# A change to a kernel

A Trainium2 kernel in Tile. Each change is traced through the code before it is run; then its result is given, and at the end why.

## The inputs

From the reference program:

~~~python
D_MODEL = 1024
BATCH = 1
SEQ = 2048
DEPTH = 1
GRID_W = 64
CTX_LEN = 256
HEAD_DIM = 64
ATTN_WIDTH = D_MODEL // 2
N_Q_HEADS = ATTN_WIDTH // HEAD_DIM
N_KV_HEADS = N_Q_HEADS // 4
Q_PER_KV = N_Q_HEADS // N_KV_HEADS
KV_WIDTH = N_KV_HEADS * HEAD_DIM
WINDOW = 128
BLOCK = 128
ROPE_BASE = 10000.0
RWKV_WIDTH = D_MODEL // 2
RWKV_HEAD_DIM = 64
RWKV_HEADS = RWKV_WIDTH // RWKV_HEAD_DIM
DECAY_LORA = 32
ICLR_LORA = 32
GATE_LORA = 96
RWKV_IN_WIDTH = 3 * RWKV_WIDTH + DECAY_LORA + ICLR_LORA + GATE_LORA
SHORT_CONV = 3
N_BRANCHES = 2
IN_WIDTH = ATTN_WIDTH + 2 * KV_WIDTH + RWKV_IN_WIDTH + N_BRANCHES * D_MODEL
D_FF = 4 * D_MODEL
N_MOD = 6
NORM_EPS = 1e-6
LNX_EPS = 1e-5 * RWKV_HEAD_DIM
IN_SPLITS = [ATTN_WIDTH, ATTN_WIDTH + KV_WIDTH, ATTN_WIDTH + 2 * KV_WIDTH,
             ATTN_WIDTH + 2 * KV_WIDTH + RWKV_IN_WIDTH]
kernel_name = "hybrid_gqa_rwkv7_dit_block"
_drawn_inputs = setup_inputs
def setup_inputs(seed: int = 0) -> dict:
    key = jax.random.key(seed)
    ks = iter(jax.random.split(key, 32))
    def nrm(shape, s):
        return jax.random.normal(next(ks), shape, jnp.float32) * s
    D = D_MODEL
    L = DEPTH
    conv_base = jnp.asarray([0.25, 1.0, 0.25], jnp.float32)[None, :, None]
    return {
        "x": nrm((BATCH, SEQ, D), 1.0),
        "c": nrm((BATCH, D), 1.0),
        "ctx": nrm((BATCH, CTX_LEN, D), 1.0),
        "c_ctx": nrm((D,), 1.0),
        "w_ada": nrm((L, D, N_MOD * D), 0.5 * D ** -0.5),
        "b_ada": nrm((L, N_MOD * D), 0.02),
        "norm1_g": 1.0 + nrm((L, D), 0.05),
        "w_in": nrm((L, D, IN_WIDTH), D ** -0.5),
        "sink": nrm((L, N_Q_HEADS), 0.5),
        "conv_w": conv_base + nrm((L, SHORT_CONV, RWKV_IN_WIDTH), 0.05),
        "decay_w0": nrm((L, 2, RWKV_WIDTH), 0.5),
        "decay_w2": nrm((L, 2, DECAY_LORA, RWKV_WIDTH), DECAY_LORA ** -0.5),
        "iclr_a0": nrm((L, 2, RWKV_WIDTH), 0.5),
        "iclr_a2": nrm((L, 2, ICLR_LORA, RWKV_WIDTH), ICLR_LORA ** -0.5),
        "gate_g2": nrm((L, GATE_LORA, RWKV_WIDTH), GATE_LORA ** -0.5),
        "k_k": 1.0 + nrm((L, RWKV_WIDTH), 0.1),
        "k_a": 1.0 + nrm((L, RWKV_WIDTH), 0.1),
        "r_k": nrm((L, RWKV_HEADS, RWKV_HEAD_DIM), 0.1),
        "lnx_w": 1.0 + nrm((L, RWKV_WIDTH), 0.05),
        "lnx_b": nrm((L, RWKV_WIDTH), 0.02),
        "w_branch_attn": nrm((L, ATTN_WIDTH, D), ATTN_WIDTH ** -0.5),
        "w_branch_rwkv": nrm((L, RWKV_WIDTH, D), RWKV_WIDTH ** -0.5),
        "w_out": nrm((L, D, D), D ** -0.5),
        "norm2_g": 1.0 + nrm((L, D), 0.05),
        "w_mlp_up": nrm((L, D, D_FF), D ** -0.5),
        "w_mlp_down": nrm((L, D_FF, D), D_FF ** -0.5),
        "norm_f_g": 1.0 + nrm((D,), 0.05),
    }
def setup_inputs(seed=0):
    import zlib
    import numpy as np
    out = dict(_drawn_inputs(seed))
    spreads = {}
    factors = {'ctx': 5.159,
     'norm1_g': 3.713,
     'sink': 8.0,
     'decay_w0': 3.491,
     'decay_w2': 3.727,
     'k_k': 200.0,
     'k_a': 3.036,
     'lnx_w': 64.0,
     'lnx_b': 200.0,
     'norm2_g': 8.0}
    for name, (base, spread) in spreads.items():
        noise = np.random.default_rng([zlib.crc32(name.encode()), seed]).standard_normal(out[name].shape)
        drawn = base * np.exp(spread * noise) if base else spread * noise
        out[name] = jnp.asarray(drawn.astype(out[name].dtype))
    for name, factor in factors.items():
        out[name] = (out[name] * factor).astype(out[name].dtype)
    return out
~~~

## The kernel

This version passes the check below. Parts that the changes do not touch are left out, as marked.

~~~python
from contextlib import ExitStack
import concourse.bass as bass
import concourse.tile as tile
from concourse import mybir
from concourse._compat import with_exitstack
F32 = mybir.dt.float32
F32R = mybir.dt.float32r
BF16 = mybir.dt.bfloat16
AF = mybir.ActivationFunctionType
ALU = mybir.AluOpType
AX = mybir.AxisListType
PSUM = bass.MemoryType.PSUM
DRAM = bass.MemoryType.DRAM
P = 128
D = 1024
KC = D // P
SEQ = 2048
CTX = 256
T = CTX + SEQ
H = 8
NP = 4
C = 64
NCH = T // C
W = 256
NW = T // W
CW = W // C
# ... lines 27 to 32 left out
C_MA, C_LB, C_DL, C_KS, C_ZERO, N_CC = 0, 128, 256, 260, 262, 263
GL8R, GBL = 1024, 256
THIRDS = (((0, 256), (256, 512)), ((1280, 384), (768, 512)), ((1664, 384), (2048, 256)))
@with_exitstack
def tile_hybrid_block(ctx: ExitStack, tc: tile.TileContext, io: dict, out: bass.AP, dbg=None, stop=99):
    nc = tc.nc
    act, dve, pool, pe, sp = nc.scalar, nc.vector, nc.gpsimd, nc.tensor, nc.sync
    dram = ctx.enter_context(tc.tile_pool(name="dram", bufs=1, space=DRAM))
    u_d = dram.tile([14, P, T], F32, name="u_d")
    q_d = dram.tile([NP, P, SEQ], F32, name="q_d")
    k_d = dram.tile([P, T], F32, name="k_d")
    g_d = dram.tile([16, P, SEQ], F32, name="g_d")
    h_d = dram.tile([P, KC, GL8R], F32, name="h_d")
    ka_d = dram.tile([2, NCH, P, NP, C], F32, name="ka_d")
    rho_d = dram.tile([2, NCH, P, NP, C], F32, name="rho_d")
    v_d = dram.tile([2, T, 2, NP, C], F32, name="v_d")
# ... lines 49 to 54 stand in the diff
    pp = const.tile([P, N_PP], F32, name="pp")
    sp.dma_start(out=pp, in_=io["pp"])
    ident = const.tile([P, P], F32, name="ident")
    sp.dma_start(out=ident, in_=io["ident"])
    expo = const.tile([P, 16], F32, name="expo")
    pool.memset(expo, -0.5)
    p12 = ExitStack()
    keep = p12.enter_context(tc.tile_pool(name="keep", bufs=1))
    cc = keep.tile([P, N_CC], F32, name="cc")
    sp.dma_start(out=cc, in_=io["cc"])
# ... lines 65 to 79 left out
    dve.tensor_scalar(out=kaa, in0=col(O_KA, 4), scalar1=-0.5, scalar2=1.0, op0=ALU.mult, op1=ALU.add)
# ... lines 81 to 85 left out
    sp.dma_start(out=cin, in_=io["cT"])
    act.activation(sil, cin, AF.Tanh, scale=0.5)
    dve.scalar_tensor_tensor(out=sil, in0=sil, scalar=1.0, in1=cin, op0=ALU.add, op1=ALU.mult)
    dve.tensor_scalar(out=sil, in0=sil, scalar1=0.5, scalar2=None, op0=ALU.mult)
    w_ada = io["w_ada"].rearrange("(k p) n -> p k n", p=P)
    silr = keep.tile([P, KC, 16, 2], F32, name="silr")
    dve.tensor_copy(silr, sil.unsqueeze(2).broadcast_to([P, KC, 16, 2]))
    def ada_rows(ps, k, wt, n):
        for q in range(4):
            pe.matmul(ps[32 * q:32 * q + 32, :n], silr[:, k], wt[:, q * n:(q + 1) * n], start=True, stop=True,
# ... lines 96 to 102 stand in the diff
        xs = []
        for t in range(t0, t0 + n, P):
            x = xpool.tile([P, D], F32, name="x")
            sp.dma_start(out=x, in_=io["ctx"][t:t + P] if t < CTX else io["x"][t - CTX:t - CTX + P])
# ... lines 107 to 113 stand in the diff
            sp.dma_start(out=wt, in_=w_ada[:, k, 0:2 * D])
            ps = adaps.tile([P, 512], F32, name="mod_ps")
            ada_rows(ps, k, wt, 512)
            if k == 0:
                dve.tensor_copy(rows, ps)
            else:
                dve.tensor_tensor(out=rows, in0=ps, in1=rows, op=ALU.add)
        ps = adaps.tile([P, 4, P], F32, name="mod_ps")
        for j in range(4):
            pe.transpose(ps[:, j], rows[:, j * P:(j + 1) * P], ident)
        for q in range(4):
            dve.tensor_tensor(out=mod1[:, q // 2, q % 2 * 4:q % 2 * 4 + 4], in0=ps[:, :, 32 * q:32 * q + 2],
                              in1=col(O_B + 4 * q, 4).unsqueeze(2).broadcast_to([P, 4, 2]), op=ALU.add)
        dve.scalar_tensor_tensor(out=mod1[:, 1], in0=mod1[:, 1], scalar=1.0,
                                 in1=col(O_G1, KC).unsqueeze(2).broadcast_to([P, KC, 2]),
# ... lines 129 to 134 stand in the diff
    def rstd_of(pl, x, tag, ss=None, sqtag=None, sqbufs=1):
        sq = pl.tile([P, D], BF16, name=f"sq_{tag}", tag=sqtag or f"sq_{tag}", bufs=sqbufs)
        if ss is None:
            ss = pl.tile([P, 1], F32, name=f"ss_{tag}")
            act.activation(sq, x, AF.Square, accum_out=ss)
        pool.tensor_scalar(out=ss, in0=ss, scalar1=1.0 / D, scalar2=1e-6, op0=ALU.mult, op1=ALU.add)
        pool.tensor_tensor(out=ss, in0=ss, in1=expo[:, 0:1], op=ALU.pow)
        return ss
    def split_w(pl, src, n, tag, hb, lb):
        lo = pl.tile([P, n], F32R, name=f"lo_{tag}", bufs=lb)
        hi = pl.tile([P, n], F32R, name=f"hi_{tag}", bufs=hb)
        return hi, lo
    def norm_block(t0, n, tag):
        hi = hpool.tile([P, KC, n], F32R, name=f"hh_{t0}", tag=f"hh{tag}")
        lo = hpool.tile([P, KC, n], F32R, name=f"hl_{t0}", tag=f"hl{tag}")
# ... lines 150 to 170 left out
    def load_w(kind, c0, m):
        lo = wpool.tile([P, KC, P], F32R, name="w_lo")
        hi = wpool.tile([P, KC, P], F32R, name="w_hi")
        raw = wpool.tile([P, KC, P], F32, name="w_raw", bufs=2)
# ... lines 175 to 189 left out
    def rope(ps, t0, n, dst):
        l0 = t0 - CTX
        cs = epool.tile([P, 2, 512], F32, name="cs", bufs=1)
        sp.dma_start(out=cs[:, :, :n], in_=io["rope"][:, :, l0:l0 + n])
# ... lines 194 to 203 left out
    def project(blocks, hs, gs):
        for kind, g, c0, m in gs:
            wh, wl = load_w(kind, c0, m)
# ... lines 207 to 240 left out
    def constants():
        c1 = prep.tile([P, N_C1], F32, name="c1")
        sp.dma_start(out=c1, in_=io["c1"])
        lora = []
        for nm in ("decay_w2", "iclr_a2"):
            wr = prep.tile([96, 2, 512], F32R, name=f"{nm}_r")
            raw = wpool.tile([P, KC, P], F32, name="lraw", tag="w_raw", bufs=2)
            raw = raw[:96].rearrange("p (d a) n -> p d (a n)", d=2)
# ... lines 249 to 254 left out
    def conv(dst, src, g, m, tmp_tag):
        o = O_CONV + 3 * g
        n = dst.shape[-1]
        act.activation(dst, src[:, 1:1 + n], AF.Copy, scale=pp[:m, o + 1:o + 2])
        dve.scalar_tensor_tensor(out=dst, in0=src[:, 0:n], scalar=pp[:m, o:o + 1], in1=dst, op0=ALU.mult, op1=ALU.add)
        dve.scalar_tensor_tensor(out=dst, in0=src[:, 2:2 + n], scalar=pp[:m, o + 2:o + 3], in1=dst,
                                 op0=ALU.mult, op1=ALU.add)
    def halo(t0):
        lo = t0 == 0 or t0 == CTX
        hi = t0 + W == CTX or t0 + W == T
        return lo, hi
    def span(dst, t0):
        zl, zr = halo(t0)
        a, b = (1 if zl else 0), (W + 1 if zr else W + 2)
        if zl:
            pool.memset(dst[:, :, 0:1], 0.0)
        if zr:
            pool.memset(dst[:, :, W + 1:W + 2], 0.0)
        return slice(a, b), slice(t0 - 1 + a, t0 - 1 + b)
# ... lines 274 to 277 left out
    def prepare(t0):
# ... lines 279 to 281 left out
        ul = prep.tile([96, 3, W + 2], F32, name="ul")
        nl = 2 if isc else 3
        to, fr = span(ul[:, :nl], t0)
        for j in range(3):
            sp.dma_start(out=ul[32 * j:32 * j + 32, :2, to], in_=u_d[12, 0:64, fr].rearrange("(j p) t -> p j t", j=2))
        if not isc:
            sp.dma_start(out=ul[:, 2, to], in_=u_d[13, 0:96, fr])
        xw = []
        lw = prep.tile([96, W], F32, name="lw")
        for j in range(2):
            conv(lw, ul[:, j], 12 + j, 96, "lw")
            if j == 0:
                act.activation(lw, lw, AF.Tanh)
            x = prep.tile([96, W], F32R, name=f"xlr{j}")
            act.activation(x, lw, AF.Copy)
            dve.tensor_tensor(out=x[32:64], in0=lw[32:64], in1=x[32:64].bitcast(F32), op=ALU.subtract)
            xw.append(x)
        if not isc:
            sg = prep.tile([96, W], F32, name="sg")
            conv(sg, ul[:, 2], 14, 96, "sg")
            act.activation(sg, sg, AF.Tanh, scale=0.5)
            dve.tensor_scalar(out=sg, in0=sg, scalar1=0.5, scalar2=0.5, op0=ALU.mult, op1=ALU.add)
            sp.dma_start(out=sg_d[:, l0:l0 + W], in_=sg)
# ... lines 305 to 322 stand in the diff
                pe.transpose(vp[:, p].rearrange("t h c -> t (h c)"), rkv[p][:, 2, i * P:(i + 1) * P], ident)
            vt = prep.tile([P, 2, NP, C], F32, name="vt", bufs=2)
            act.activation(vt.rearrange("t h a c -> t a h c"), vp, AF.Copy)
# ... lines 326 to 339 stand in the diff
            for p in (2 * cpl, 2 * cpl + 1):
                nb = prp.tile([P, W], F32, name="nb_ps", tag="prp")
                pe.matmul(nb, c1[:H, C_SEL + p * P:C_SEL + (p + 1) * P], snt, start=True, stop=True)
                kk = prep.tile([P, W], F32, name="kk", bufs=3)
                dve.scalar_tensor_tensor(out=kk, in0=rkv[p][:, 1], scalar=hkk[:, p:p + 1], in1=nb, op0=ALU.mult,
                                         op1=ALU.mult)
                nkk.append(kk)
                kss.append(prep.tile([P, W], F32, name="ks", bufs=3))
            for d in range(2):
                o = (lambda a: a) if d == 0 else rv
                ka = prep.tile([P, CW, 2, C], F32, name="ka", bufs=2)
                rho = prep.tile([P, CW, 2, C], F32, name="rho", bufs=2)
                bk = prep.tile([P, CW, 2, 2, C], F32, name="bk", bufs=2)
                for e in range(2):
                    p = 2 * cpl + e
                    i = d * NP + p
                    r, k, v = rkv[p][:, 0], rkv[p][:, 1], rkv[p][:, 2]
                    kk, ks = nkk[e], kss[e]
                    zz = prp.tile([P, 2, W], F32, name="zz_ps", tag="prp")
                    for j in range(2):
                        pe.matmul(zz[:, j], lora[j][:, d, p * P:(p + 1) * P], xw[j], start=True, stop=True)
                    lam = prep.tile([P, W], F32, name="lam", bufs=2)
                    act.activation(ch(lam), o(ch(zz[:, 0])), AF.Tanh, scale=0.5, bias=hw0[:, i:i + 1])
                    ta = prep.tile([P, W], F32, name="ta", bufs=2)
# ... lines 364 to 387 left out
                pr = slice(2 * cpl, 2 * cpl + 2)
# ... lines 389 to 404 left out
    def norms(blocks):
        return [norm_block(t0, n, "a" if i == 0 else "b") for i, (t0, n) in enumerate(blocks)]
    hs = norms(THIRDS[0])
    for i, wins in enumerate(ready):
        project(THIRDS[i], hs, groups[:20])
        late = [(b, h) for b, h in zip(THIRDS[i], hs) if b[0] >= CTX + GL8R]
        if i + 1 < len(THIRDS):
            project(*zip(*late), groups[20:]) if late else None
        if i + 1 < len(THIRDS):
            hs = norms(THIRDS[i + 1])
        if i == 0:
            c1, lora = constants()
        for w in wins:
            prepare(w * W)
    project(THIRDS[-1], hs, groups[20:])
    p1.close()
    dump("u", u_d[:12]); dump("q", q_d); dump("kT", k_d); dump("vtok", vtok)
    dump("kap", ka_d); dump("rho", rho_d); dump("vv", v_d); dump("bk", bk_d); dump("bon", bon_d)
    dump("pc", pc); dump("sg", sg_d)
    if stop <= 1:
        p12.close()
        return
# ... lines 427 to 433 stand in the diff
    gtp = p2.enter_context(tc.tile_pool(name="gtp", bufs=1, space=PSUM, reuse_waits="tile"))
    oup = p2.enter_context(tc.tile_pool(name="oup", bufs=1, space=PSUM, reuse_waits="tile"))
    atp = p2.enter_context(tc.tile_pool(name="atp", bufs=2, space=PSUM, reuse_waits="tile"))
    WS = 2
    NWIN = NCH // WS
    NU = 2 * WS * NP
    NCC = CTX // C
    order = [list(range(NCH)), list(range(NCC - 1, -1, -1)) + list(range(NCH - 1, NCC - 1, -1))]
    hh = (slice(0, C), slice(C, P))
    strict = cc[:, C_MA:C_MA + C].unsqueeze(1).broadcast_to([P, NP, C])
    incl = cc[:, C_MA + C:C_MA + P].unsqueeze(1).broadcast_to([P, NP, C])
    def place(step, d):
        return (step % WS * 2 + d) * NP
    def bank(pl, name, tag):
        return pl.tile([P, 512], F32, name=name, tag=tag)
    def gram(ga, step, d):
        c = order[d][step]
        u0 = place(step, d)
        ka = rp.tile([P, NP, C], F32, name="kg")
        sp.dma_start(out=ka, in_=ka_d[d, c])
        bk = rp.tile([P, NP, P], F32, name="bkg")
        sp.dma_start(out=bk, in_=bk_d[d, c])
        g = bank(grp, "g", "gr").rearrange("p (a b) -> p a b", b=C)
        for p in range(NP):
            for r in hh:
                pe.matmul(g[r, p], bk[r, p, 0:C], ka[r, p], start=True, stop=True)
        dve.tensor_tensor(out=ga[:, u0:u0 + NP], in0=g[:, 0:NP], in1=strict, op=ALU.mult)
    def inverse(gl):
        au = rp.tile([P, 32, 32], F32, name="au", bufs=1)
        for qd in range(4):
            r = slice(qd * 32, qd * 32 + 32)
            o = qd % 2 * 32
            src = gl[r, :, o:o + 32].rearrange("p u t -> p t u")
            dve.transpose(out=au[r].rearrange("p t (e u) -> p t e u", e=2),
                          in_=src.unsqueeze(2).broadcast_to([32, 32, 2, NU]))
        tn = rp.tile([P, 16, 32], F32, name="tn", bufs=1)
        sp.dma_start(out=tn, in_=io["eye"])
# ... lines 471 to 516 left out
    def before(s):
        d, c = s.d, s.c
        s.ka = rp.tile([P, 2, NP, C], F32, name="ka", bufs=3)
        s.rho = rp.tile([P, NP, C], F32, name="rho", bufs=3)
        bk = rp.tile([P, NP, 2, C], F32, name="bks")
        src = bk_d[d, c].rearrange("p a (b t) -> p a b t", b=2)
        vs = v_d[d, c * C:(c + 1) * C]
        for h, r in enumerate(hh):
            sp.dma_start(out=s.ka[r, h], in_=ka_d[d, c, r])
        sp.dma_start(out=s.rho, in_=rho_d[d, c])
        sp.dma_start(out=bk[0:C], in_=src[0:C])
        for a in range(2):
            sp.dma_start(out=bk[C:P, :, 1 - a], in_=src[C:P, :, a])
        for h in range(2):
            sp.dma_start(out=s.w[hh[1 - h], :, h].rearrange("t u a c -> t u (a c)"),
                         in_=vs[:, h].rearrange("t a c -> t (a c)").unsqueeze(1).broadcast_to([C, 2, NP * C]))
        bh = rp.tile([P, NP, P], F32, name="bh", bufs=1)
        pool.tensor_tensor(out=bh, in0=bk.rearrange("p a b t -> p a (b t)"),
                           in1=pc[:, d, :, c:c + 1].broadcast_to([P, NP, P]), op=ALU.mult)
        tb = bank(auxp, "tb", "aux").rearrange("p (a b) -> p a b", a=NP)
        for p in range(NP):
            pe.transpose(tb[:, p], bh[:, p], ident)
        s.bt = rp.tile([P, NP, P], F32, name="bt", bufs=3)
        act.activation(s.bt, tb, AF.Copy)
        s.bm = rp.tile([P, 2, NP, C], F32, name="bm", bufs=3)
# ... lines 542 to 550 stand in the diff
        d, c, w = s.d, s.c, s.w
        xp = rp.tile([P, NP, C], F32, name="xp")
        for h, r in enumerate(hh):
            pool.tensor_tensor(out=xp[r], in0=w[r, 1, h], in1=pc[r, d, :, c:c + 1].broadcast_to([C, NP, C]), op=ALU.mult)
        cp = chp.tile([P, 2, NP, C], F32, name=f"ch{d}")
        for p in range(NP):
            for h, r in enumerate(hh):
                pe.matmul(cp[r, 0, p], s.ka[:, h, p], w[:, 1, h, p], start=True, stop=True)
        g = rp.tile([P, NP, C], F32, name="g")
        dve.tensor_copy(g, cp[:, 0])
        for p in range(NP):
            for r in hh:
                pe.matmul(cp[r, 0, p], st[r, s.u + p], g[r, p], start=True, stop=True)
        act.activation(w[0:C, 0, 0], cp[0:C, 0], AF.Copy)
        dve.tensor_copy(w[C:P, 0, 1], cp[C:P, 0])
        if nxt is not None:
            for p in range(NP):
                for h, r in enumerate(hh):
                    pe.matmul(cp[r, 0, p], s.bt[:, p, r], w[:, 0, h, p], start=True, stop=True)
            for h, r in enumerate(hh):
                dve.tensor_tensor(out=nxt.w[r, 1, h], in0=xp[r], in1=cp[r, 0], op=ALU.add)
# ... lines 572 to 590 left out
        sp.dma_start(out=y_d[lc], in_=ysb)
# ... lines 592 to 597 left out
    NB = SEQ // P
    nsink = ap_.tile([P, H], F32, name="nsink")
    sinkb = ap_.tile([P, H], F32, name="sinkb")
    sp.dma_start(out=sinkb, in_=io["sink"].partition_broadcast(P))
# ... lines 602 to 607 left out
    sp.dma_start(out=am, in_=io["amask"])
# ... lines 609 to 613 left out
    HB = NB // 4
# ... lines 615 to 619 left out
    def key_span(n):
        q = n // HB * HB
        return max(q - 1, 0), min(q + HB + 1, NB)
    def load_k(at, t0, n):
        for g in range(2):
            for o in range(0, n, 512):
                m = min(512, n - o)
                raw = ap_.tile([P, 512], F32, name="kraw", tag="pT", bufs=3)
# ... lines 628 to 640 left out
    def attention(n):
# ... lines 642 to 651 left out
        lo = max(n - 1, 0)
        hi = min(n + 2, NB)
# ... lines 654 to 691 left out
        ts = ap_.tile([P, 2, NP, P], F32, name="ts", bufs=1)
# ... lines 693 to 719 left out
        sp.dma_start(out=ya_d[:, :, n * P:(n + 1) * P].rearrange("a p t -> p a t"), in_=ob)
    def ada2(m):
# ... lines 722 to 732 left out
        ps = bank(atp, "adt", "at")
        for j in range(2):
            pe.transpose(ps[:, j * P:(j + 1) * P], rows[:, j * P:(j + 1) * P], ident)
        for j in range(2):
            dve.tensor_tensor(out=mod2[:, m, j:KC:2], in0=ps[:, j * P:(j + 1) * P:32],
                              in1=pp[:, O_B + 16 + m * KC + j:O_B + 16 + (m + 1) * KC:2], op=ALU.add)
        yield
    def load_gw(c0):
        lo = gap.tile([P, KC, P], F32R, name="gw_lo", bufs=2)
        hi = gap.tile([P, KC, P], F32R, name="gw_hi", bufs=2)
        raw = gap.tile([P, KC, P], F32, name="gw_raw", bufs=2)
        sp.dma_start(out=raw, in_=w_in[:, :, c0:c0 + P])
        act.activation(hi, raw, AF.Copy)
        pool.tensor_tensor(out=lo, in0=raw, in1=hi.bitcast(F32), op=ALU.subtract)
        return hi, lo
    def load_h(t0):
        hi = gap.tile([P, KC, GBL], F32R, name="gh")
        lo = gap.tile([P, KC, GBL], F32R, name="gl")
        for k in range(0, KC, 2):
            raw = gap.tile([P, 2, GBL], F32, name="graw", bufs=2)
            sp.dma_start(out=raw, in_=h_d[:, k:k + 2, t0:t0 + GBL])
            act.activation(hi[:, k:k + 2], raw, AF.Copy)
            pool.tensor_tensor(out=lo[:, k:k + 2], in0=raw, in1=hi[:, k:k + 2].bitcast(F32), op=ALU.subtract)
        return hi, lo
    def gate(t0, g, hi, lo):
        wh, wl = load_gw(groups[20 + g][2])
        ps = bank(gtp, "gt", "gt")
        gemm(ps, wh, wl, hi, lo, P, GBL)
# ... lines 761 to 766 stand in the diff
    cur = [open_step(0, d) for d in range(2)]
    for d in range(2):
        for h, r in enumerate(hh):
            pool.memset(cur[d].w[r, 1, h], 0.0)
        before(cur[d])
# ... lines 772 to 777 stand in the diff
                nxt = open_step(step + 1, d) if step + 1 < NCH else None
                chain(sts[w], cur[d], nxt)
                cur[d] = nxt
                if nxt is not None:
# ... lines 782 to 798 stand in the diff
    if stop <= 2:
        return
    x1_d = dram.tile([SEQ, D], F32, name="x1_d")
    h2_d = dram.tile([SEQ // P, P, KC, P], F32, name="h2_d")
    TB = 512
    dve.scalar_tensor_tensor(out=mod2[:, 2], in0=mod2[:, 2], scalar=1.0, in1=col(O_G2, KC), op0=ALU.add, op1=ALU.mult)
    late = ctx.enter_context(tc.tile_pool(name="late", bufs=1, reuse_waits="tile"))
    gate2 = late.tile([P, D], F32, name="gate2")
    p3 = ExitStack()
    mo = p3.enter_context(tc.tile_pool(name="mo", bufs=1, reuse_waits="tile"))
    mw = p3.enter_context(tc.tile_pool(name="mw", bufs=1, reuse_waits="tile"))
    mb = p3.enter_context(tc.tile_pool(name="mb", bufs=2, reuse_waits="tile"))
    mp = p3.enter_context(tc.tile_pool(name="mp", bufs=2, reuse_waits="tile"))
    mpb = p3.enter_context(tc.tile_pool(name="mpb", bufs=3, space=PSUM, reuse_waits="tile"))
    mtr = p3.enter_context(tc.tile_pool(name="mtr", bufs=2, space=PSUM, reuse_waits="tile"))
    mps = p3.enter_context(tc.tile_pool(name="mps", bufs=2, space=PSUM, reuse_waits="tile"))
    mt2 = p3.enter_context(tc.tile_pool(name="mt2", bufs=1, space=PSUM, reuse_waits="tile"))
    g2 = mb.tile([96, 512], F32, name="g2", bufs=1)
    sp.dma_start(out=g2, in_=io["gate_g2"])
# ... lines 818 to 837 stand in the diff
        yT = mp.tile([P, NP, TB], F32, name="yT", bufs=1)
        for i in range(TB // C):
            sp.dma_start(out=yT[:, :, i * C:(i + 1) * C], in_=y_d[t0 // C + i])
        yn = []
        for i in range(TB // P):
            ps = mtr.tile([P, 512], F32, name="mt")
            for p in range(NP):
                pe.transpose(ps[:, p * P:(p + 1) * P], yT[:, p, i * P:(i + 1) * P], ident)
            y3 = ps.rearrange("p (h c) -> p h c", c=C)
            s1 = mp.tile([P, 2, H], F32, name="s1")
            dve.tensor_reduce(out=s1[:, 0], in_=y3, axis=AX.X, op=ALU.add)
            dve.tensor_scalar(out=s1[:, 0], in0=s1[:, 0], scalar1=-1.0 / C, scalar2=None, op0=ALU.mult)
            yc = mp.tile([P, H, C], F32, name="yc", bufs=4)
            dve.tensor_tensor(out=yc, in0=y3, in1=s1[:, 0].unsqueeze(2).broadcast_to([P, H, C]), op=ALU.add)
            sq = mp.tile([P, H, C], F32, name="ysq", bufs=1)
            act.activation(sq, yc, AF.Square)
            dve.tensor_reduce(out=s1[:, 1], in_=sq, axis=AX.X, op=ALU.add)
            pool.tensor_scalar(out=s1[:, 1], in0=s1[:, 1], scalar1=1.0 / C, scalar2=1e-5 * C, op0=ALU.mult, op1=ALU.add)
            pool.tensor_tensor(out=s1[:, 1], in0=s1[:, 1], in1=expo[:, :H], op=ALU.pow)
            pool.tensor_tensor(out=yc, in0=yc, in1=s1[:, 1].unsqueeze(2).broadcast_to([P, H, C]), op=ALU.mult)
            yn.append(yc.rearrange("p h c -> p (h c)"))
        sgt = mp.tile([96, TB], F32, name="sgt", bufs=1)
        sp.dma_start(out=sgt, in_=sg_d[:, t0:t0 + TB])
        yh = mp.tile([P, NP, TB], F32R, name="yr_h", bufs=1)
        yl = mp.tile([P, NP, TB], F32R, name="yr_l", bufs=1)
        for p in range(NP):
            ps = mtr.tile([P, 512], F32, name="mt")
            for i in range(TB // P):
                pe.transpose(ps[:, i * P:(i + 1) * P], yn[i][:, p * P:(p + 1) * P], ident)
            yw = mp.tile([P, TB], F32, name="yw")
            act.activation(yw, ps, AF.Identity, scale=col(O_LW + p), bias=col(O_LB + p))
            bt = mp.tile([P, TB], F32, name="btile")
            sp.dma_start(out=bt, in_=bon_d[p, :, t0:t0 + TB])
            pool.tensor_tensor(out=yw, in0=yw, in1=bt, op=ALU.add)
            gp = mtr.tile([P, 512], F32, name="mt")
            pe.matmul(gp, g2[:, p * P:(p + 1) * P], sgt, start=True, stop=True)
# ... lines 874 to 886 stand in the diff
        for kh in range(2):
            ps = mt2.tile([P, 4, P], F32, name="mt2")
            hf = mw.tile([P, 4, P], F32, name="h2f", tag="wt", bufs=2)
            for k in range(4):
                pe.transpose(ps[:, k], x[:, (kh * 4 + k) * P:(kh * 4 + k + 1) * P], ident)
            for k in range(4):
                sc, bi = mod2[:, 2, kh * 4 + k:kh * 4 + k + 1], mod2[:, 1, kh * 4 + k:kh * 4 + k + 1]
                if k % 2:
                    act.activation(hf[:, k], ps[:, k], AF.Identity, scale=sc, bias=bi)
                else:
                    dve.tensor_scalar(out=hf[:, k], in0=ps[:, k], scalar1=sc, scalar2=bi, op0=ALU.mult, op1=ALU.add)
            sp.dma_start(out=h2_d[i, :, kh * 4:kh * 4 + 4], in_=hf)
    wo_h = mo.tile([P, KC, D], F32R, name="wo_h")
    wo_l = mo.tile([P, KC, D], F32R, name="wo_l")
    def merge_weights():
# ... lines 902 to 904 left out
        for m, half, dst in ((0, 0.5, gate1), (3, 1.0, (gate2[:, 0:512], gate2[:, 512:D]))):
            for hf in range(2):
                ps = mtr.tile([P, 512], F32, name="mt")
                for k in range(4):
                    dg = mw.tile([P, P], F32, name="dg", tag="x1t", bufs=2)
                    dve.tensor_scalar(out=dg, in0=ident, scalar1=mod2[:, m, hf * 4 + k:hf * 4 + k + 1],
                                      scalar2=half, op0=ALU.mult, op1=ALU.mult)
                    pe.matmul(ps[:, k * P:(k + 1) * P], ones, dg, start=True, stop=True)
                dve.tensor_copy(dst[hf], ps)
        w_out = io["w_out"].rearrange("(k p) n -> p k n", p=P)
        for k in range(KC):
            raw = mw.tile([P, D], F32, name="x1t", bufs=2)
            sp.dma_start(out=raw, in_=w_out[:, k])
            for hf in range(2):
                cs = slice(hf * 512, (hf + 1) * 512)
                dve.tensor_tensor(out=raw[:, cs], in0=raw[:, cs], in1=gate1[hf], op=ALU.mult)
# ... lines 921 to 949 stand in the diff
            for hf in range(2):
                cs = slice(hf * 512, (hf + 1) * 512)
                ps = mps.tile([P, 512], F32, name="mm")
                for k in range(KC):
                    lh, ll = mh[:, k, i * P:(i + 1) * P], ml[:, k, i * P:(i + 1) * P]
                    pe.matmul(ps, lh, wo_h[:, k, cs], start=(k == 0), stop=False)
                    pe.matmul(ps, lh, wo_l[:, k, cs], start=False, stop=False)
                    pe.matmul(ps, ll, wo_h[:, k, cs], start=False, stop=(k == KC - 1))
                dve.tensor_tensor(out=x[:, cs], in0=ps, in1=x[:, cs], op=ALU.add)
            sp.dma_start(out=x1_d[t0 + i * P:t0 + (i + 1) * P], in_=x)
            second_norm(x, tb * (TB // P) + i)
    p3.close()
# ... lines 962 to 964 left out
    p4 = ExitStack()
    hp = p4.enter_context(tc.tile_pool(name="h2", bufs=1, reuse_waits="tile"))
    fd = p4.enter_context(tc.tile_pool(name="fd", bufs=4, reuse_waits="tile"))
    fx = p4.enter_context(tc.tile_pool(name="fx", bufs=1, reuse_waits="tile"))
    fp = p4.enter_context(tc.tile_pool(name="fp", bufs=2, reuse_waits="tile"))
    fw = p4.enter_context(tc.tile_pool(name="fw", bufs=2, reuse_waits="tile"))
    fps = p4.enter_context(tc.tile_pool(name="fps", bufs=3, space=PSUM, reuse_waits="tile"))
    fds = p4.enter_context(tc.tile_pool(name="fds", bufs=5, space=PSUM, reuse_waits="tile"))
# ... lines 973 to 977 left out
    def split_raw(hi, lo, src, gate=None, eng=pool):
        raw = fw.tile(list(hi.shape), F32, name="raw", bufs=2)
        sp.dma_start(out=raw, in_=src)
# ... lines 981 to 984 left out
    def up_weights(fg):
        ws = []
        for j in range(fg * FG, (fg + 1) * FG):
            pl = fx if j % 4 == 3 else fw
            hi, lo = [pl.tile([P, KC, P], F32R, name=f"up_{a}{j % 4}", bufs=1) for a in "hl"]
# ... lines 990 to 992 left out
    def down_weights(fg):
        ws = []
        for j in range(fg * FG, (fg + 1) * FG):
            hi, lo = [fd.tile([P, D], F32R, name=f"dn_{a}") for a in "hl"]
# ... lines 997 to 999 left out
    def begin(hf):
# ... lines 1001 to 1003 left out
        for b, (hh, hl) in enumerate(h2):
            if b:
                up.append(up_weights(1))
            for i in range(TB // P):
                ts = slice(i * P, (i + 1) * P)
# ... lines 1009 to 1023 left out
    def down_tile(first, dn, g, i, acc):
        gh, glo = g
        for nf in range(2):
            cs = slice(nf * 512, (nf + 1) * 512)
# ... lines 1028 to 1040 left out
        sp.dma_start(out=out[0, t0:t0 + P], in_=x)
# ... lines 1042 to 1045 left out
    sp.dma_start(out=gfb, in_=io["gf"].partition_broadcast(P))
# ... lines 1047 to 1049 left out
        def down(fg, dn, g, b, tiles=range(NI)):
# ... lines 1051 to 1082 left out
def layout(inputs):
    import numpy as np
    I = {k: np.asarray(v) for k, v in inputs.items()}
# ... lines 1086 to 1088 left out
    io = {}
# ... lines 1090 to 1094 left out
        io[n] = I[n][0]
# ... lines 1096 to 1099 left out
    conv = []
# ... lines 1101 to 1110 left out
    cc = np.zeros((P, N_CC), f)
# ... lines 1112 to 1135 left out
    row = np.repeat(np.arange(SEQ // 64, dtype=f), 64)
# ... lines 1137 to 1152 left out
def kernel(**inputs):
# ... lines 1154 to 1158 left out
    io = {k[3:]: nc.dram_tensor(k, v.shape, mybir.dt.from_np(v.dtype), kind="ExternalInput").ap()
# ... lines 1160 to 1165 left out
~~~

## The check

Each version is built for the chip and then run in the instruction-level simulator with its race detector on. The run must end, and the outputs must be finite and agree with the reference within bounds. A version can fail by a data race, a semaphore race, a deadlock, NaN or inf, wrong values, a read of memory that it has not written, or a refusal by the build. The simulator fills memory that was never written with NaN and refuses most reads of bytes that still belong to an earlier tile. Tile gives a tile its slot at its first write; tiles of one tag take their slots in the order in which the code first writes them, while other ready work may be reordered; a deadlock over slots is found when the kernel is built.

## Change 1, to the kernel above

~~~diff
--- before.py
+++ after.py
@@ -49,6 +49,7 @@
     bk_d = dram.tile([2, NCH, P, NP, 2 * C], F32, name="bk_d")
     y_d = dram.tile([SEQ // C, P, NP, C], F32, name="y_d")
     ya_d = dram.tile([NP, P, SEQ], F32, name="ya_d")
+    ma_d = dram.tile([KC, P, SEQ], F32, name="ma_d")
     bon_d = dram.tile([NP, P, SEQ], F32, name="bon_d")
     sg_d = dram.tile([96, SEQ], F32, name="sg_d")
     const = ctx.enter_context(tc.tile_pool(name="const", bufs=1))
@@ -96,7 +97,6 @@
                       tile_position=(0, 32 * q))
     p1 = ExitStack()
     prep = p1.enter_context(tc.tile_pool(name="prep", bufs=1, side="right"))
-    epool = p1.enter_context(tc.tile_pool(name="ev", bufs=2, side="right"))
     wpool = p1.enter_context(tc.tile_pool(name="w1", bufs=2, side="right"))
     xpool = p1.enter_context(tc.tile_pool(name="xin", bufs=4, side="right"))
     def load_x(t0, n):
@@ -107,7 +107,7 @@
             xs.append(x)
         return xs
     ahead = load_x(0, 512)
-    with tc.tile_pool(name="ada", bufs=6) as adap, tc.tile_pool(name="adaps", bufs=2, space=PSUM) as adaps:
+    with tc.tile_pool(name="ada", bufs=8) as adap, tc.tile_pool(name="adaps", bufs=2, space=PSUM) as adaps:
         rows = adap.tile([P, 512], F32, name="ada_rows", bufs=1)
         for k in range(KC):
             wt = adap.tile([P, 2 * D], F32, name="ada_w")
@@ -129,6 +129,7 @@
                                  op0=ALU.add, op1=ALU.mult)
     dump("mod1", mod1)
     hpool = p1.enter_context(tc.tile_pool(name="hT", bufs=1))
+    epool = p1.enter_context(tc.tile_pool(name="ev", bufs=2))
     acc = p1.enter_context(tc.tile_pool(name="acc", bufs=3, space=PSUM))
     trp = p1.enter_context(tc.tile_pool(name="trp", bufs=2, space=PSUM))
     prp = p1.enter_context(tc.tile_pool(name="prp", bufs=3, space=PSUM))
@@ -305,18 +306,31 @@
         rkv = []
         ssp = prp.tile([P, W // P, H], F32, name="ss_ps", tag="prp")
         for p in range(NP):
-            u3 = prep.tile([P, 3, W + 2], F32, name="u3", bufs=2)
-            to, fr = span(u3, t0)
-            sp.dma_start(out=u3[:, :, to], in_=u_d[p:12:NP, :, fr].rearrange("j p t -> p j t"))
+            u1 = prep.tile([P, 1, W + 2], F32, name="u1", bufs=2)
+            to, fr = span(u1, t0)
+            sp.dma_start(out=u1[:, 0, to], in_=u_d[NP + p, :, fr])
             x3 = prep.tile([P, 3, W], F32, name="x3", bufs=4)
-            for j in range(3):
-                conv(x3[:, j], u3[:, j], 4 * j + p, P, "x3")
+            conv(x3[:, 1], u1[:, 0], NP + p, P, "x3")
             sq = prep.tile([P, W], F32, name="ksq", bufs=1)
             act.activation(sq, x3[:, 1], AF.Square, scale=col(O_KK + p))
             for i in range(W // P):
                 pe.matmul(ssp[:, i, 2 * p:2 * p + 2], sq[:, i * P:(i + 1) * P], c1[:, C_HS:C_HS + 2],
                           start=True, stop=True)
             rkv.append(x3)
+        sn = prep.tile([P, W // P, H], F32, name="sn")
+        dve.tensor_scalar(out=sn, in0=ssp, scalar1=1e-24, scalar2=None, op0=ALU.max)
+        pool.tensor_tensor(out=sn, in0=sn, in1=expo.rearrange("p (a b) -> p a b", b=H), op=ALU.pow)
+        snp = prp.tile([H, W], F32, name="snt_ps", tag="prp")
+        for i in range(W // P):
+            pe.transpose(snp[:, i * P:(i + 1) * P], sn[:, i, :], ident)
+        snt = prep.tile([H, W], F32, name="snt")
+        act.activation(snt, snp, AF.Copy)
+        for p, x3 in enumerate(rkv):
+            u2 = prep.tile([P, 2, W + 2], F32, name="u2", bufs=2)
+            to, fr = span(u2, t0)
+            sp.dma_start(out=u2[:, :, to], in_=u_d[p:12:2 * NP, :, fr].rearrange("j p t -> p j t"))
+            for j in range(2):
+                conv(x3[:, 2 * j], u2[:, j], 2 * NP * j + p, P, "x3")
         for i in range(W // P):
             vp = prp.tile([P, NP, 2, C], F32, name="vt_ps", tag="prp")
             for p in range(NP):
@@ -326,14 +340,6 @@
             sp.dma_start(out=v_d[0, t0 + i * P:t0 + (i + 1) * P], in_=vt)
             back = v_d[1, t0 + i * P:t0 + (i + 1) * P].rearrange("(b t) h a c -> b t h a c", b=2)
             sp.dma_start(out=back[:, ::-1], in_=vt)
-        sn = prep.tile([P, W // P, H], F32, name="sn")
-        dve.tensor_scalar(out=sn, in0=ssp, scalar1=1e-24, scalar2=None, op0=ALU.max)
-        pool.tensor_tensor(out=sn, in0=sn, in1=expo.rearrange("p (a b) -> p a b", b=H), op=ALU.pow)
-        snp = prp.tile([H, W], F32, name="snt_ps", tag="prp")
-        for i in range(W // P):
-            pe.transpose(snp[:, i * P:(i + 1) * P], sn[:, i, :], ident)
-        snt = prep.tile([H, W], F32, name="snt")
-        act.activation(snt, snp, AF.Copy)
         bon = None if isc else prep.tile([P, NP, W], F32, name="bon")
         for cpl in range(NP // 2):
             nkk, kss = [], []
@@ -427,7 +433,6 @@
     p2 = ExitStack()
     rp = p2.enter_context(tc.tile_pool(name="rp", bufs=2, reuse_waits="tile"))
     ap_ = p2.enter_context(tc.tile_pool(name="attn", bufs=1, reuse_waits="tile"))
-    gap = p2.enter_context(tc.tile_pool(name="gates", bufs=1, reuse_waits="tile"))
     chp = p2.enter_context(tc.tile_pool(name="chp", bufs=1, space=PSUM, reuse_waits="tile"))
     auxp = p2.enter_context(tc.tile_pool(name="auxp", bufs=1, space=PSUM, reuse_waits="tile"))
     grp = p2.enter_context(tc.tile_pool(name="grp", bufs=1, space=PSUM, reuse_waits="tile"))
@@ -542,9 +547,13 @@
         for h, r in enumerate(hh):
             g = bank(auxp, "gb", "aux").rearrange("p (b a t) -> p b a t", b=2, a=NP)
             q = hh[1 - h]
-            for p in range(NP):
-                pe.matmul(g[:, 0, p], bk[r, p].rearrange("p b t -> p (b t)"), s.rho[r, p], start=True, stop=True)
-                pe.matmul(g[q, 1, p], bk[r, p, 1 - h], s.ka[r, h, p], start=True, stop=True)
+            for p, o in [(0, h), (0, 1 - h), (1, h), (0, 2), (2, h), (1, 1 - h), (3, h), (1, 2), (2, 1 - h), (2, 2), (3, 1 - h), (3, 2)]:
+                if o == 3:
+                    pe.matmul(g[:, 0, p], bk[r, p].rearrange("p b t -> p (b t)"), s.rho[r, p], start=True, stop=True)
+                elif o < 2:
+                    pe.matmul(g[hh[o], 0, p], bk[r, p, o], s.rho[r, p], start=True, stop=True)
+                else:
+                    pe.matmul(g[q, 1, p], bk[r, p, 1 - h], s.ka[r, h, p], start=True, stop=True)
             dve.tensor_tensor(out=s.bm[:, h], in0=g[:, 0], in1=incl, op=ALU.mult)
             dve.tensor_tensor(out=s.ka[q, h], in0=g[q, 1], in1=strict[q], op=ALU.mult)
     def chain(st, s, nxt):
@@ -761,6 +770,38 @@
         ob = gap.tile([P, GBL], F32, name="gob", bufs=2)
         act.activation(ob, ps[:, :GBL], AF.Tanh, scale=0.5)
         sp.dma_start(out=g_d[g, :, t0:t0 + GBL], in_=ob)
+    def branch_weights(brp, raw_of):
+        hi = brp.tile([P, NP, D], F32R, name="wa_h")
+        lo = brp.tile([P, NP, D], F32R, name="wa_l")
+        w = io["w_branch_attn"].rearrange("(h a c) n -> h c a n", h=2, a=NP)
+        for j in range(KC):
+            cs = slice(j * P, (j + 1) * P)
+            raw = raw_of([P, NP, P])
+            for h, r in enumerate(hh):
+                sp.dma_start(out=raw[r], in_=w[h, :, :, cs])
+            act.activation(hi[:, :, cs], raw, AF.Copy)
+            pool.tensor_tensor(out=lo[:, :, cs], in0=raw, in1=hi[:, :, cs].bitcast(F32), op=ALU.subtract)
+        return hi, lo
+    def branch(brp, raw_of, wa, t):
+        ts = slice(t * GBL, (t + 1) * GBL)
+        hi = brp.tile([P, NP, GBL], F32R, name="ya_h")
+        lo = brp.tile([P, NP, GBL], F32R, name="ya_l")
+        for a in range(0, NP, 2):
+            raw = raw_of([P, 2, GBL])
+            sp.dma_start(out=raw, in_=ya_d[a:a + 2, :, ts].rearrange("a p t -> p a t"))
+            act.activation(hi[:, a:a + 2], raw, AF.Copy)
+            pool.tensor_tensor(out=lo[:, a:a + 2], in0=raw, in1=hi[:, a:a + 2].bitcast(F32), op=ALU.subtract)
+        for j in range(KC):
+            cs = slice(j * P, (j + 1) * P)
+            gt = brp.tile([P, GBL], F32, name="gt", bufs=2)
+            sp.dma_start(out=gt, in_=g_d[j, :, ts])
+            ps = bank(gtp, "gt", "gt")
+            for k in range(NP):
+                pe.matmul(ps[:, :GBL], wa[0][:, k, cs], hi[:, k], start=(k == 0), stop=False)
+                pe.matmul(ps[:, :GBL], wa[0][:, k, cs], lo[:, k], start=False, stop=False)
+                pe.matmul(ps[:, :GBL], wa[1][:, k, cs], hi[:, k], start=False, stop=(k == NP - 1))
+            dve.scalar_tensor_tensor(out=gt, in0=gt, scalar=1.0, in1=ps[:, :GBL], op0=ALU.add, op1=ALU.mult)
+            sp.dma_start(out=ma_d[j, :, ts], in_=gt)
     gate_work = [(t0, g) for t0 in range(0, GL8R, GBL) for g in range(16)]
     AHEAD = 3
     sts = [window(w) for w in range(AHEAD)]
@@ -772,6 +813,9 @@
     load_k(0, 0, CTX)
     hs = None
     mods = (x for m in range(4) for x in ada2(m))
+    pg = ExitStack()
+    gap = pg.enter_context(tc.tile_pool(name="gates", bufs=1, reuse_waits="tile"))
+    seen = held = done = 0
     for w in range(NWIN):
         for step in range(w * WS, w * WS + WS):
             for d in range(2):
@@ -782,17 +826,27 @@
                     before(nxt)
         if w + AHEAD < NWIN:
             sts.append(window(w + AHEAD))
-        if w < NB:
-            if w % HB == 0:
-                b0, b1 = key_span(w)
+        while seen < min(NB, (w + 1) * NB // 15):
+            if seen % HB == 0:
+                b0, b1 = key_span(seen)
                 load_k(CTX, CTX + b0 * P, (b1 - b0) * P)
-            attention(w)
-            for _ in range(3):
-                next(mods, None)
-            for t0, g in gate_work[4 * w:4 * w + 4]:
-                if g == 0:
-                    hs = load_h(t0)
-                gate(t0, g, *hs)
+            attention(seen)
+            seen += 1
+        for _ in range(3):
+            next(mods, None)
+        for t0, g in gate_work[6 * w:6 * w + 6]:
+            if g == 0:
+                hs = load_h(t0)
+            gate(t0, g, *hs)
+        if w == 11:
+            pg.close()
+            brp = p2.enter_context(tc.tile_pool(name="branch", bufs=1, reuse_waits="tile"))
+            def raw_of(shape):
+                return brp.tile(shape, F32, name="raw", tag="raw", bufs=2)
+            wa = branch_weights(brp, raw_of)
+        while w >= 11 and done < (min(2 * (w - 11 + 1), seen // 2) if w < NWIN - 1 else SEQ // GBL):
+            branch(brp, raw_of, wa, done)
+            done += 1
     p2.close()
     p12.close()
     dump("y", y_d); dump("ya", ya_d)
@@ -818,20 +872,12 @@
     def split(dh, dl, src):
         act.activation(dh, src, AF.Copy)
         pool.tensor_tensor(out=dl, in0=src, in1=dh.bitcast(F32), op=ALU.subtract)
-    w_br = [io["w_branch_attn"], io["w_branch_rwkv"]]
-    def load_branch(b, j):
-        lo = mb.tile([P, NP, P], F32R, name=f"br_lo{b}", bufs=2)
-        hi = mb.tile([P, NP, P], F32R, name=f"br_hi{b}", bufs=2)
-        raw = mb.tile([P, NP, P], F32, name="br_raw", bufs=2)
-        w = w_br[b][:, j * P:(j + 1) * P]
-        if b == 0:
-            w = w.rearrange("(h a c) n -> h c a n", h=2, a=NP)
-            for h in range(2):
-                sp.dma_start(out=raw[h * C:h * C + C], in_=w[h])
-        else:
-            sp.dma_start(out=raw, in_=w.rearrange("(a p) n -> p a n", p=P))
-        act.activation(hi, raw, AF.Copy)
-        pool.tensor_tensor(out=lo, in0=raw, in1=hi.bitcast(F32), op=ALU.subtract)
+    def load_branch(j):
+        lo = mb.tile([P, NP, P], F32R, name="br_lo")
+        hi = mb.tile([P, NP, P], F32R, name="br_hi")
+        raw = mb.tile([P, NP, P], F32, name="br_raw")
+        sp.dma_start(out=raw, in_=io["w_branch_rwkv"][:, j * P:(j + 1) * P].rearrange("(a p) n -> p a n", p=P))
+        split(hi, lo, raw)
         return hi, lo
     def rwkv_out(tb):
         t0 = tb * TB
@@ -874,13 +920,6 @@
             dve.tensor_tensor(out=yw, in0=gp, in1=yw, op=ALU.mult)
             split(yh[:, p], yl[:, p], yw)
         return yh, yl
-    def attn_out(tb):
-        yah = mb.tile([P, NP, TB], F32R, name="ya_h", bufs=1)
-        yal = mb.tile([P, NP, TB], F32R, name="ya_l", bufs=1)
-        yar = mp.tile([P, NP, TB], F32, name="yT", bufs=1)
-        sp.dma_start(out=yar, in_=ya_d[:, :, tb * TB:(tb + 1) * TB].rearrange("a p t -> p a t"))
-        split(yah, yal, yar)
-        return yah, yal
     def second_norm(x, i):
         ss = rstd_of(mw, x, "n2")
         dve.tensor_scalar(out=x, in0=x, scalar1=ss, scalar2=None, op0=ALU.mult)
@@ -921,29 +960,28 @@
             act.activation(wo_h[:, k], raw, AF.Copy)
             (pool, dve)[k % 2].tensor_tensor(out=wo_l[:, k], in0=raw, in1=wo_h[:, k].bitcast(F32), op=ALU.subtract)
     blocks = (1, 0, 2, 3)
-    br = [rwkv_out(blocks[0]), attn_out(blocks[0])][::-1]
+    br = rwkv_out(blocks[0])
     for at, tb in enumerate(blocks):
         t0 = tb * TB
         mh = mo.tile([P, KC, TB], F32R, name="m_h", bufs=1)
         ml = mo.tile([P, KC, TB], F32R, name="m_l", bufs=1)
         for j in range(KC):
             gt = mb.tile([P, 2, TB], F32, name="gt")
-            for b in range(2):
-                sp.dma_start(out=gt[:, b], in_=g_d[b * KC + j, :, t0:t0 + TB])
-            for b, (sh, sl) in enumerate(br):
-                wh, wl = load_branch(b, j)
-                ps = mpb.tile([P, 512], F32, name="mb")
-                for k in range(NP):
-                    pe.matmul(ps, wh[:, k], sh[:, k], start=(k == 0), stop=False)
-                    pe.matmul(ps, wh[:, k], sl[:, k], start=False, stop=False)
-                    pe.matmul(ps, wl[:, k], sh[:, k], start=False, stop=(k == NP - 1))
-                dve.scalar_tensor_tensor(out=gt[:, b], in0=gt[:, b], scalar=1.0, in1=ps, op0=ALU.add, op1=ALU.mult)
+            sp.dma_start(out=gt[:, 0], in_=ma_d[j, :, t0:t0 + TB])
+            sp.dma_start(out=gt[:, 1], in_=g_d[KC + j, :, t0:t0 + TB])
+            wh, wl = load_branch(j)
+            ps = mpb.tile([P, 512], F32, name="mb")
+            for k in range(NP):
+                pe.matmul(ps, wh[:, k], br[0][:, k], start=(k == 0), stop=False)
+                pe.matmul(ps, wh[:, k], br[1][:, k], start=False, stop=False)
+                pe.matmul(ps, wl[:, k], br[0][:, k], start=False, stop=(k == NP - 1))
+            dve.scalar_tensor_tensor(out=gt[:, 1], in0=gt[:, 1], scalar=1.0, in1=ps, op0=ALU.add, op1=ALU.mult)
             dve.tensor_tensor(out=gt[:, 0], in0=gt[:, 0], in1=gt[:, 1], op=ALU.add)
             split(mh[:, j], ml[:, j], gt[:, 0])
         if at == 0:
             merge_weights()
         if at + 1 < len(blocks):
-            br = [rwkv_out(blocks[at + 1]), attn_out(blocks[at + 1])][::-1]
+            br = rwkv_out(blocks[at + 1])
         for i in range(TB // P):
             x = mw.tile([P, D], F32, name="x1t", bufs=2)
             sp.dma_start(out=x, in_=io["x"][t0 + i * P:t0 + (i + 1) * P])
~~~

### Trace

1. Hunks in order.
- a. New DRAM tile `ma_d` [8, 128, 2048].
- b. `epool` leaves the right side and opens after `hpool`; `ada` goes from 6 to 8 bufs.
- c. `prepare`: `u3` becomes `u1` (k only) and `u2` (r, v); the `sn`/`snp`/`snt` block moves ahead of the `vt_ps` loop; tag `prp`, 3 slots.
- d. `gap` opens later, under `pg`.
- e. `before`: the matmuls into bank `gb` are split into 64-partition halves and reordered.
- f. New `branch_weights`, `branch`: pool `brp`, PSUM tag `gt`, reads `ya_d`, `g_d`, writes `ma_d`.
- g. Main loop: new schedule for `attention`, `gate`, `pg.close()`, `branch`.
- h. Phase 3: `load_branch(j)` for rwkv only, `attn_out` removed, `gt[:, 0]` loaded from `ma_d`.

2. Hunk b, space. `ada_w` is [128, 2048] fp32, 8 KiB a partition: 8 bufs take 64 KiB, up from 48. `epool` is no longer open then and gives back at least `cs`, 4 KiB. `hpool` is not yet open while `ada` lives; it later holds two [8, 384] and two [8, 512] fp32 tiles, 56 KiB, on the same side, against 50 KiB for the old `ada`. The growth is 16 KiB less `epool`; its tiles are left out, so the total cannot be formed. In the later part of phase 1 the same pools are open as before. `u1` plus `u2` hold 3 × 258 floats × 2 bufs, the same as `u3`.

3. Hunk c, indices. Old slab for (j, p) is `4 * j + p`. `u_d[NP + p]` is j = 1, with conv group `NP + p`. `u_d[p:12:2 * NP]` gives p and p + 8: for p = 0 slabs 0, 8; for p = 3 slabs 3, 11. These go to `x3[:, 0]` and `x3[:, 2]` with groups p and 8 + p. Both match. `span(u1, t0)` zeroes `dst[:, :, 0:1]` on a three-dimensional tile; for t0 = 0, `to` = 1:258 and `fr` = 0:257, equal lengths. `x3[:, 2]` is written before the `vt_ps` transposes read it, and four `x3` tiles live in `bufs=4`.

4. Hunk c, tag `prp`. Order of first writes is now `ssp`, `snp`, `vp`, `vp`, `nb`. `ssp` is released by `dve.tensor_scalar(out=sn, in0=ssp`, `snp` by `act.activation(snt, snp`. Neither reader needs a later tile of the tag, so the slots turn over.

5. Hunk e, coverage. The list holds (p, h), (p, 1-h), (p, 2) for p = 0..3: twelve entries, `o == 3` never occurs. The old matmul had stationary `bk[r, p]` as (b t), so output partition b·64 + t. The new `g[hh[o], 0, p]` from `bk[r, p, o]` is that half. `g[q, 1, p]` is unchanged. Every matmul has `start=True, stop=True`. The Trainium skill, "PSUM — Partial Sum Buffer", states that the first flag clears bits and leaves data, so earlier outputs in the bank survive.

6. Hunk e, bank conflict? The same page states that different row tiles may not write one bank at once, while column tiles may. Within one h every operand starts at `r`, so all twelve share a row tile; only the column tile varies, (r, 0) or (r, 64). The Trainium skill, "TensorE: Matmul & The Clock Gate", states that matmuls start and end in program order and that the column tile is the output's start partition, here 0 or 64. The row tile changes only between h = 0 and h = 1, where `g = bank(auxp, "gb", "aux")` is a new tile with one slot, waiting on the two `dve.tensor_tensor` reads. That line closes it.

7. Hunk g, attention. `(w + 1) * 16 // 15`: w = 0 gives 1, w = 11 gives 12, w = 13 gives 14, w = 14 gives 16. Blocks 0..15 each run once; `load_k` runs at `seen` = 0, 4, 8, 12. At w = 14 blocks 14 and 15 both lie in `key_span(12)` = (11, 16). `mods` now advances 54 times against 48, with a default after exhaustion.

8. Hunk g, gates. `gate_work` has 4 × 16 = 64 items; six a trip ends at w = 10 with slice 60:66, four items. `g == 0` falls at items 0, 16, 32, 48, so `load_h` precedes each group; item 16 is inside w = 2, after items 12..15 have used the old `hs`. From w = 11 the slices are empty, so `gap` is unused after `pg.close()`. `gap` was opened after all `p2` pools and is closed before `brp` opens, in stack order. Whether `load_k`, `attention`, `window` or `ada2` take tiles from `gap` is in lines left out; the printed ones use `ap_`, `rp`, `grp`, `atp`. `load_k(0, 0, CTX)` runs before `gap` exists and its printed tile is from `ap_`.

9. `brp` space against `gap`. `gap`: three `gw` tags at 2 × 4 KiB = 24, `gh`, `gl` 16, `graw` 4, `gob` 2: 46 KiB. `brp`: `wa_h`, `wa_l` 32, `ya_h`, `ya_l` 8, `raw` 2 × 2 = 4, `gt` 2: 46 KiB. Equal, so it fits where `gap` stood.

10. `branch` counts. w = 11: min(2, 6) = 2; w = 12: min(4, 6) = 4; w = 13: min(6, 7) = 6; w = 14: min(8, 8) = 8. Block t reads `ya_d` columns 256t..256t+255, written by `attention(2t)` and `attention(2t + 1)`; `done < seen // 2` keeps both earlier in program order. `g_d[j]` for tokens below 1024 comes from `gate` (done by w = 10); above 1024 from `project(..., groups[20:])` in phase 1, whose blocks 1280, 1664 and 2048 cover 1280..2303, i.e. latent 1024..2047. `ya_d`, `g_d`, `ma_d` are pool tiles, so Tile tracks the DMAs.

11. `branch` arithmetic. `w[h, :, :, cs]` is [c, a, 128] into `raw[r]`, the layout of the old `b == 0` path. `hi`, `lo` are filled over all eight `cs`; both `ya` halves over a = 0, 2. The three-term accumulation has `start` on k = 0 only, one group per bank. `(gt + 1) * ps[:, :GBL]` has one PSUM input on VectorE; GpSimd touches SBUF only. The PSUM tag `gt` in `gtp` and the SBUF tile `gt` in `brp` are separate pools. Per j: load `gt`, matmul, DVE frees `ps`, store frees `gt`; no step waits on a later tile. The moving size 256 with F32R equals `GBL` in `gate`.

12. Hunk h. `ma_d[j]` is written for t = 0..7, all 2048 columns, before phase 3. `gt[:, 0]` holds the gated attention branch, `gt[:, 1]` uses `g_d[KC + j]` with `br` = (yh, yl); the sum is as before. `mb` has `bufs=2`, so the `br_*` tags keep two slots. Removing `attn_out` drops only its own use of `yT`, `ya_h`, `ya_l`; space shrinks.

13. Weighing. No fault follows from the printed lines. The riskiest new access is the reordered matmul run into `gb`, closed by the common row slice `r` and the fresh `bank(auxp, "gb", "aux")` per h. Next come the `ada` growth and the reuse of `gap`'s bytes by `brp`, which match at 46 KiB. The version is expected to pass.

Verdict before the run: it passes the check (chance of passing: 72 in 100).

### Result

The version passed the check.

## Why change 1 passed

A near version failed with a data race:

~~~text
PsumBankConflict: PSUM bank conflict (core 0): PE WRITE(gb_10094) and the earlier PE WRITE(gb_10094) both use PSUM bank 2, partitions 0-31, and nothing orders them: the earlier instruction is PE instruction #4521 and engine PE is only synchronized with PE instructions through #4520. PSUM collision: two Tensor Engine matmuls from different row tiles (stationary operands at SBUF partitions 0 and 64, tiling mode 64x64) write the same PSUM bank quadrant (partitions 0-63 and 0-63) without ordering. The PE array runs different row tiles of one tiling mode concurrently; on trn2 this is NRT error 1004 (PSUM_COLLISION) at 4 or more fp32 columns per matmul and silently wrong sums at 1-2 columns.
[cut]
~~~

From that version to this one (the hunks that bear on the fault; 7 others are left out):

~~~diff
--- before.py
+++ after.py
@@ -540,18 +545,16 @@
         act.activation(s.bt, tb, AF.Copy)
         s.bm = rp.tile([P, 2, NP, C], F32, name="bm", bufs=3)
-        for e in range(0, NP, 2):
-            pr = slice(e, e + 2)
-            g = bank(auxp, "gb", "aux").rearrange("p (b a t) -> p b a t", b=4, a=2)
-            for p in range(e, e + 2):
-                for h, o in ((0, 0), (0, 1), (1, 0), (0, 2), (1, 2), (1, 1)):
-                    r, q = hh[h], hh[1 - h]
-                    if o < 2:
-                        pe.matmul(g[hh[o], h, p - e], bk[r, p, o], s.rho[r, p], start=True, stop=True)
-                    else:
-                        pe.matmul(g[q, 2, p - e], bk[r, p, 1 - h], s.ka[r, h, p], start=True, stop=True)
-            dve.tensor_tensor(out=s.bm[:, :, pr], in0=g[:, 0:2], in1=incl2, op=ALU.mult)
-            for h in range(2):
-                q = hh[1 - h]
-                dve.tensor_tensor(out=s.ka[q, h, pr], in0=g[q, 2], in1=strict[q, 0:2], op=ALU.mult)
+        for h, r in enumerate(hh):
+            g = bank(auxp, "gb", "aux").rearrange("p (b a t) -> p b a t", b=2, a=NP)
+            q = hh[1 - h]
+            for p, o in [(0, h), (0, 1 - h), (1, h), (0, 2), (2, h), (1, 1 - h), (3, h), (1, 2), (2, 1 - h), (2, 2), (3, 1 - h), (3, 2)]:
+                if o == 3:
+                    pe.matmul(g[:, 0, p], bk[r, p].rearrange("p b t -> p (b t)"), s.rho[r, p], start=True, stop=True)
+                elif o < 2:
+                    pe.matmul(g[hh[o], 0, p], bk[r, p, o], s.rho[r, p], start=True, stop=True)
+                else:
+                    pe.matmul(g[q, 1, p], bk[r, p, 1 - h], s.ka[r, h, p], start=True, stop=True)
+            dve.tensor_tensor(out=s.bm[:, h], in0=g[:, 0], in1=incl, op=ALU.mult)
+            dve.tensor_tensor(out=s.ka[q, h], in0=g[q, 1], in1=strict[q], op=ALU.mult)
     def chain(st, s, nxt):
         d, c, w = s.d, s.c, s.w
~~~

The riskiest place is the run of twelve matmuls into `gb` in `before`. The deciding rule comes from the Trainium skill, "PSUM — Partial Sum Buffer", and from the message: unordered TensorE writes from different row tiles of one tiling mode into one bank quadrant collide.

Here `for h, r in enumerate(hh):` encloses `g = bank(auxp, "gb", "aux")`. All twelve matmuls of one tile read `bk[r, ...]`, so they share a row tile. The row tile changes only with a new tile in the one-slot tag, whose first write waits for both `dve.tensor_tensor` reads of the old one.

The near version looped `for h, o in ((0, 0), (0, 1), (1, 0), ...` inside one `gb` tile. Entry (0, 0) writes `g[hh[0], 0, ...]` from SBUF partition 0, and (1, 0) writes `g[hh[0], 1, ...]` from partition 64. Both land on partitions 0-63, so they are likely the pair reported. Their columns differ, which does not separate them.

`gram` also mixes row tiles in one bank, but `g[r, p]` keeps each on its own partitions. The skill's vendor quote forbids sharing the bank at all, while its measurement and the message speak of bank and quadrant. The chip was not run.

The trace in hindsight. Step 6 decided it, naming the common slice `r` and the fresh `gb` tile per h.

Step 3 is false in "for t0 = 0, `to` = 1:258 and `fr` = 0:257". There `t0 + W == CTX` (0 + 256 = 256), so both halos are zeroed: `to` = 1:257, `fr` = 0:256. The lengths still agree.

Step 2 could not total the space because the `epool` tiles are left out, and step 8 could not see whether left-out lines take tiles from `gap`. The pass settles both for the build and the simulator: `ada` at 8 bufs fits, and nothing fails after `pg.close()`.

To carry over. When matmuls with 64-partition operands are split or reordered inside one PSUM tile, list for each the start partition of its stationary operand and the partitions it writes. Two of one tiling mode with different starts must not write the same quadrant of the bank unless a new tile, a wait or an explicit drain separates them.
